# A change to a kernel

A Trainium2 kernel in Tile for eight cores. Each change is traced through the code before it is run; then its result is given, and at the end why.

## The inputs

From the reference program:

~~~python
D_MODEL = 2048
BATCH = 1
SEQ = 256
DEPTH = 2
GRID_W = 64
CTX_LEN = 256
N_MIXERS = 3
EXPAND = 2
D_BRANCH = EXPAND * D_MODEL
FNET_GROUPS = 16
FNET_GROUP_DIM = D_BRANCH // FNET_GROUPS
ATTN_HEAD_DIM = 64
ATTN_Q_HEADS = D_BRANCH // ATTN_HEAD_DIM
ATTN_KV_HEADS = 8
ATTN_GROUP = ATTN_Q_HEADS // ATTN_KV_HEADS
WINDOW = 128
ATTN_BLOCK = 128
ROPE_BASE = 10000.0
GMLP_CHUNK = 128
GMLP_GROUPS = 16
GMLP_GROUP_DIM = D_BRANCH // GMLP_GROUPS
EPS = 1e-6
NEG_INF = -1e30
kernel_name = 'hybrid_fnet_swa_gmlp_prefix_dit'
_drawn_inputs = setup_float32
def setup_float32(seed: int = 0) -> dict:
    key = jax.random.key(0)
    ks = jax.random.split(key, 18)
    n_of = [len(range(m, DEPTH, N_MIXERS)) for m in range(N_MIXERS)]
    kvw2 = 2 * ATTN_KV_HEADS * ATTN_HEAD_DIM
    def nrm(k, shape, s):
        return jax.random.normal(k, shape, jnp.float32) * s
    return {
        'x': nrm(ks[0], (BATCH, SEQ, D_MODEL), 1.0),
        'c': nrm(ks[1], (BATCH, D_MODEL), 1.0),
        'ctx': nrm(ks[2], (BATCH, CTX_LEN, D_MODEL), 1.0),
        'c_ctx': nrm(ks[3], (D_MODEL,), 1.0),
        'norm_g': 1.0 + nrm(ks[4], (DEPTH, D_MODEL), 0.02),
        'ada_w': nrm(ks[5], (DEPTH, D_MODEL, 3 * D_MODEL), 0.5 * D_MODEL ** -0.5),
        'ada_b': nrm(ks[6], (DEPTH, 3 * D_MODEL), 0.02),
        'w_out': nrm(ks[7], (DEPTH, D_BRANCH, D_MODEL), D_BRANCH ** -0.5),
        'fnet_w_in': nrm(ks[8], (n_of[0], D_MODEL, 2 * D_BRANCH), D_MODEL ** -0.5),
        'fnet_w_mix': nrm(ks[9], (n_of[0], FNET_GROUPS, FNET_GROUP_DIM, FNET_GROUP_DIM), FNET_GROUP_DIM ** -0.5),
        'attn_w_in': nrm(ks[10], (n_of[1], D_MODEL, 2 * D_BRANCH + kvw2), D_MODEL ** -0.5),
        'attn_sink': nrm(ks[11], (n_of[1], ATTN_Q_HEADS), 0.5),
        'gmlp_w_in': nrm(ks[12], (n_of[2], D_MODEL, 3 * D_BRANCH), D_MODEL ** -0.5),
        'gmlp_w_s': nrm(ks[13], (n_of[2], GMLP_GROUPS, GMLP_CHUNK, GMLP_CHUNK), GMLP_CHUNK ** -0.5),
        'gmlp_b_s': 1.0 + nrm(ks[14], (n_of[2], GMLP_GROUPS, GMLP_CHUNK), 0.02),
        'gmlp_ln_g': 1.0 + nrm(ks[15], (n_of[2], D_BRANCH), 0.02),
        'gmlp_ln_b': nrm(ks[16], (n_of[2], D_BRANCH), 0.02),
        'final_g': 1.0 + nrm(ks[17], (D_MODEL,), 0.02),
    }
def setup_float32(seed=0):
    import zlib
    import numpy as np
    out = dict(_drawn_inputs(seed))
    spreads = {}
    factors = {'ctx': 4.084, 'norm_g': 8.0, 'ada_b': 4.499, 'attn_sink': 8.0, 'final_g': 2.823}
    for name, (base, spread) in spreads.items():
        noise = np.random.default_rng([zlib.crc32(name.encode()), seed]).standard_normal(out[name].shape)
        drawn = base * np.exp(spread * noise) if base else spread * noise
        out[name] = __import__('jax').numpy.asarray(drawn.astype(out[name].dtype))
    for name, factor in factors.items():
        out[name] = (out[name] * factor).astype(out[name].dtype)
    return out
def setup_inputs():
    return {k: jnp.asarray(v).astype(jnp.bfloat16) for k, v in setup_float32(0).items()}
~~~

## The kernel

This version passes the check below.

~~~python
import numpy as np
import ml_dtypes
import concourse.bass as bass
from concourse import mybir
BF = mybir.dt.bfloat16
HF = mybir.dt.float16
F32 = mybir.dt.float32
FR = mybir.dt.float32r
AF = mybir.ActivationFunctionType
OP = mybir.AluOpType
AXL = mybir.AxisListType
AX = ("core_a", "core_b", "hbm")
GROUPS = [list(range(8))]
EPS = 1e-6
D = 2048
def input_shard_spec():
    return {
        "x": (None, None, None),
        "c": (None, AX),
        "c_ctx": (AX,),
        "ada_w": (None, AX, None),
        "w_out": (None, None, None),
        "fnet_w_mix": (None, AX, None, None),
        "attn_sink": (None, AX),
        "final_g": (AX,),
    }
def _consts():
    n = np.arange(256)
    ang = 2 * np.pi * np.outer(n, n) / 256
    cs = np.concatenate([np.cos(ang) / 16, np.sin(ang) / 16], 1)
    cs = cs.reshape(2, 128, 512).transpose(1, 0, 2).reshape(128, 1024)
    eye = np.eye(128)
    rot = np.zeros((128, 128))
    for j in range(128):
        if j % 32 < 16:
            rot[j + 16, j] = -1.0
        else:
            rot[j - 16, j] = 1.0
    pos = np.arange(256)
    inv = 10000.0 ** (-np.arange(16) / 16)
    ar, ac = (pos // 64)[:, None] * inv, (pos % 64)[:, None] * inv
    full = np.concatenate([ar, ar, ac, ac], 1).T
    full = np.concatenate([full, full], 0)
    cos, sin = np.cos(full), np.sin(full)
    h = np.concatenate([eye, cs, rot, cos, sin], 1).astype(np.float16)
    q = np.arange(128)
    m = np.zeros((128, 2, 128))
    m[:, 0] = np.where(q[None, :] <= q[:, None], 0, -1e30)
    m[:, 1] = np.where(q[None, :] >= q[:, None], 0, -1e30)
    b = np.concatenate([eye, np.ones((128, 128)), m.reshape(128, 256)], 1).astype(ml_dtypes.bfloat16)
    return h, b, eye.astype(np.float32)
def kernel(tc, ins, outs):
    nc = tc.nc
    sync, act, dve, pe, pool = nc.sync, nc.scalar, nc.vector, nc.tensor, nc.gpsimd
    pid = sync.partition_id()
    ch_h, ch_b, ch_f = _consts()
    t_h = nc.inline_tensor(ch_h, name="const_h")
    t_b = nc.inline_tensor(ch_b, name="const_b")
    t_f = nc.inline_tensor(ch_f, name="const_f")
    with (
        tc.sbuf_pool(name="sb", bufs=1) as sb,
        tc.psum_pool(name="ps", bufs=1) as ps,
        tc.manual_schedule(),
    ):
        NB = {"A": 2, "B": 4, "W": 2}
        def psum(tag, shape=(128, 512), dt=F32):
            return ps.tile(list(shape), dt, tag=tag, name="ps" + tag, bufs=NB[tag])
        class Exchanges:
            def __init__(self, outs):
                self.block = tc.collective(replica_groups=GROUPS, shared_outs=[o if isinstance(o, bass.AP) else o[:] for o in outs], sems=len(outs))
                self.cc = self.block.__enter__()
                self.due = []
            def cast(self, out, in_, **kind):
                sem = self.cc.sems[len(self.due)]
                inc = self.cc.remote_dma_broadcast_einops(out, in_, remote_sem=sem, **kind)
                self.due.append((sem, inc, out))
                return self.cc.last_trigger
            def take(self, n):
                sem, inc, out = self.due[n]
                self.cc.wait_inc(sem, inc, acquire=[out])
            def close(self):
                self.block.__exit__(None, None, None)
        AG = "R p f -> S p R f"
        A2A = "R p S f -> S p R f"
        def after(d, o):
            tc.add_manual_dep(d.ins, o.ins.name, mybir.DependencyInfo(mybir.DependencyClass.Sync, mybir.DependencyReason.DATA),
                              reason="leaves the DMA queues to an exchange")
        gate = [None]
        depth = [0]
        big = []
        def load(out, in_, bulk=True):
            d = sync.dma_start(out=out, in_=in_)
            if gate[0] is not None:
                after(d, gate[0])
                gate[0] = None
            if bulk:
                if depth[0] and len(big) >= depth[0]:
                    after(d, big[-depth[0]])
                big.append(d)
            return d
        xt0 = sb.tile([128, 2, 8, 8, 32], HF, tag="w16b", name="XT", bufs=2)
        XT = [[xt0[:, 0], xt0[:, 1]], [sb.tile([128, 8, 8, 32], HF, tag="pr", name="XTc", bufs=2)[:] for _ in range(2)]]
        agot = sb.tile([128, 8, 64], HF, name="agot")
        ex = Exchanges(XT[0] + XT[1] + [agot])
        warm = sb.tile([128, 2], F32, name="warm")
        dve.memset(warm[:], 0.0)
        act.activation(warm[:, 0:1], warm[:, 1:2], AF.Silu)
        zt = sb.tile([128, 512], HF, tag="U", name="zt")
        pool.memset(zt[:], 0.0)
        X = sb.tile([64, D], BF, tag="hT0", name="X")
        load(X[0:32, :], ins["x"][0, bass.ds(pid * 32, 32), :])
        load(X[32:64, :], ins["ctx"][0, bass.ds(pid * 32, 32), :])
        cv = sb.tile([128, 2, 2], BF, name="cv")
        CH = sb.tile([128, ch_h.shape[1]], HF, name="CH")
        CB = sb.tile([128, ch_b.shape[1]], BF, name="CB")
        IDF = sb.tile([128, 128], F32, name="IDF")
        VR = sb.tile([48, 128], BF, name="VR")
        VR2 = sb.tile([10, 128], BF, name="VR2")
        ab, ng = ins["ada_b"], ins["norm_g"]
        with nc.allow_non_contiguous_dma(reason="512 elements"):
            act.dma_start(out=cv[:, :, 0], in_=ins["c"][0, :].rearrange("(k p) -> p k", p=128))
            act.dma_start(out=cv[:, :, 1], in_=ins["c_ctx"][:].rearrange("(k p) -> p k", p=128))
        act.dma_start(out=CH[:, 0:128], in_=t_h[:, 0:128])
        act.dma_start(out=CB[:, 0:256], in_=t_b[:, 0:256])
        act.dma_start(out=VR[0:32, :], in_=ab[0, 0:4096].rearrange("(r f) -> r f", f=128))
        act.dma_start(out=VR[32:48, :], in_=ng[0, :].rearrange("(r f) -> r f", f=128))
        IDH = CH[:, 0:128]
        CS = CH[:, 128:1152].rearrange("p (m f) -> p m f", m=2)
        ROT = CH[:, 1152:1280]
        COS, SIN = CH[:, 1280:1536], CH[:, 1536:1792]
        IDB, ONEB = CB[:, 0:128], CB[:, 128:256]
        MASK = CB[:, 256:512].rearrange("p (b f) -> p b f", b=2)
        ada = ins["ada_w"]
        def load_ada(layer, c0):
            t = sb.tile([128, 2, 1024], BF, tag="ada", name="ada", bufs=6)
            load(t[:], ada[layer, :, c0 : c0 + 1024].rearrange("(k p) f -> p k f", p=128))
            return t
        own = [ab[0:1, bass.ds(pid * 256 + 4096, 256)]]
        own += [ab[1:2, bass.ds(pid * 256 + j * 2048, 256)] for j in range(3)]
        own += [ng[1:2, bass.ds(pid * 256, 256)]]
        w_in, w_at = ins["fnet_w_in"], ins["attn_w_in"]
        adaA = [load_ada(0, c0) for c0 in (0, 1024, 2048, 3072)]
        WU = sb.tile([128, 16, 512], BF, tag="w16a", name="WU")
        WZ = sb.tile([128, 16, 512], BF, tag="w16c", name="WZ")
        def load_cols(dst, w, k0, k1, col):
            n = dst.shape[2]
            load(dst[:, k0:k1, :], w[0, k0 * 128 : k1 * 128, bass.ds(col, n)].rearrange("(k p) f -> p k f", p=128))
        sv = sb.tile([128, 2, 2], HF, name="sv")
        act.activation(sv[:], cv[:], AF.Silu)
        ss = sb.tile([64, 2], F32, name="ss")
        XJ = sb.tile([64, 2, D], HF, tag="hT1", name="XJ")
        XN, junk = XJ[:, 0], XJ[:, 1].bitcast(BF)
        act.activation(junk[:, 0:1024], X[:, 0:1024], AF.Square, accum_out=ss[:, 0:1])
        mh = sb.tile([128, 1], F32, name="mh")
        dve.memset(mh[:], -0.5)
        dve.tensor_tensor_reduce(out=junk[:, 1024:], in0=X[:, 1024:], in1=X[:, 1024:], scale=1.0, scalar=0.0,
                                 op0=OP.mult, op1=OP.add, accum_out=ss[:, 1:2])
        rx = sb.tile([64, 1], F32, name="rx")
        dve.tensor_tensor(out=rx[:], in0=ss[:, 0:1], in1=ss[:, 1:2], op=OP.add)
        dve.tensor_scalar(out=rx[:], in0=rx[:], scalar1=1.0 / D, scalar2=EPS, op0=OP.mult, op1=OP.add)
        pool.tensor_tensor(out=rx[:], in0=rx[:], in1=mh[0:64], op=OP.pow)
        xnT = sb.tile([128, 2, 16, 32], HF, tag="s2a", name="xnT")
        for hf in range(2):
            dve.tensor_scalar(out=XN[:, hf * 1024 : hf * 1024 + 1024], in0=X[:, hf * 1024 : hf * 1024 + 1024],
                              scalar1=rx[:], scalar2=None, op0=OP.mult)
        pts = []
        for hf in range(2):
            pt = psum("B", (128, 8, 64), HF)
            for k in range(8):
                pe.transpose(pt[:, k], XN[:, hf * 1024 + k * 128 : hf * 1024 + k * 128 + 128], IDH[0:64, 0:64])
            pts.append(pt)
            (act.copy, dve.tensor_copy)[hf](xnT[:, 0, hf * 8 : hf * 8 + 8], pt[:, :, 0:32])
        def send_xt(s, hf):
            return ex.cast(XT[s][hf].rearrange("p r k t -> p r (k t)"),
                           xnT[:, s, hf * 8 : hf * 8 + 8].rearrange("p k t -> p (k t)"), repeat=AG)
        send_xt(0, 0)
        send_xt(0, 1)
        def load_z(zp):
            for k in range(0, 16, 8):
                load(WZ[:, k : k + 8, zp * 256 : zp * 256 + 256],
                     w_in[0, k * 128 : k * 128 + 1024, bass.ds(pid * 512 + 4096 + zp * 256, 256)].rearrange("(k p) f -> p k f", p=128))
        def ada_mm(out, tiles, t0, nt):
            for j in range(nt):
                for k in range(2):
                    pe.matmul(out[:, j, :], tiles[:, k, (t0 + j) * 128 : (t0 + j) * 128 + 128], sv[:, k, :],
                              start=(k == 0), stop=(k == 1))
        VT = sb.tile([128, 58], F32, name="VT")
        hT = [sb.tile([128, 16, 256], HF, tag="hT%d" % s, name="hT") for s in range(2)]
        md = sb.tile([128, 2, 16, 2], F32, name="md")
        def ada_mod():
            dve.tensor_reduce(out=md[:].rearrange("p i j v -> p (i j v)"), in_=agot[:].rearrange("p r f -> p f r"),
                              axis=AXL.X, op=OP.add)
            vs = VT[:, 0:16].unsqueeze(2).to_broadcast([128, 16, 2])
            vc = VT[:, 16:32].unsqueeze(2).to_broadcast([128, 16, 2])
            vg = VT[:, 32:48].unsqueeze(2).to_broadcast([128, 16, 2])
            dve.tensor_tensor(out=md[:, 0], in0=md[:, 0], in1=vs, op=OP.add)
            dve.tensor_tensor(out=md[:, 1], in0=md[:, 1], in1=vc, op=OP.add)
            dve.scalar_tensor_tensor(out=md[:, 1], in0=md[:, 1], scalar=1.0, in1=vg, op0=OP.add, op1=OP.mult)
        def make_h(s, hf):
            for kk in range(8):
                o = hT[s][:, hf * 8 + kk, :].rearrange("p (r t) -> p r t", r=8)
                dve.tensor_scalar(out=o, in0=XT[s][hf][:, :, kk, :], scalar1=md[:, 1, hf * 8 + kk, s : s + 1],
                                  scalar2=md[:, 0, hf * 8 + kk, s : s + 1], op0=OP.mult, op1=OP.add)
        vt_ps = psum("W", (128, 48), BF)
        pe.transpose(vt_ps[:], VR[:], IDB[0:48, 0:48])
        act.copy(VT[:, 0:48], vt_ps[:])
        pa = psum("W", (128, 4, 8, 2))
        for i in range(4):
            ada_mm(pa[:, i], adaA[i], 0, 8)
        part = sb.tile([128, 64], HF, name="apart")
        gate[0] = dve.tensor_copy(part[:], pa[:].rearrange("p i j v -> p (i j v)"))
        for k0, k1 in ((0, 2), (2, 4), (4, 8), (8, 12), (12, 14), (14, 16)):
            load_cols(WU, w_in, k0, k1, pid * 512)
        depth[0] = 4
        load_z(0)
        load(CH[:, 128:1152], t_h[:, 128:1152], False)
        WM = sb.tile([128, 2, 2, 256], BF, name="WM")
        for g in range(2):
            load(WM[:, :, g, :], ins["fnet_w_mix"][0, g].rearrange("(t p) d -> p t d", p=128), False)
        load_z(1)
        depth[0] = 3
        CT = sb.tile([128, 2, 256], HF, name="CT")
        ex.cast(agot[:], part[:], repeat=AG)
        for n in range(3):
            ex.take(n)
        pd = psum("A")
        for _ in range(9):
            pe.matmul(pd[:], zt[:, 0:128], zt[:], start=True, stop=True)
        ada_mod()
        make_h(0, 0)
        make_h(0, 1)
        def u_mm(s, pu, k0, k1, fill=None):
            for k in range(k0, k1):
                if fill is not None:
                    next(fill, None)
                for t in range(2):
                    pe.matmul(pu[t][:], hT[s][:, k, t * 128 : t * 128 + 128], WU[:, k, :], start=(k == 0), stop=(k == 15))
        U = [sb.tile([128, 2, 512], HF, tag="U", name="U") for s in range(2)]
        PQ = [sb.tile([128, 2, 2, 256], HF, tag="q8", name="PQ", bufs=2) for s in range(2)]
        SZ = [sb.tile([128, 4, 256], HF, tag="SZ", name="SZ") for s in range(2)]
        Y = [sb.tile([128, 4, 256], HF, tag="Y", name="Y") for s in range(2)]
        def u_ev(s, pu):
            act.copy(U[s][:, 0], pu[0][:])
            (act.copy if s else dve.tensor_copy)(U[s][:, 1], pu[1][:])
        def z_pair(s, zp, mid=None):
            pz = psum("A", (128, 2, 256))
            for i in range(2):
                if i and mid is not None:
                    mid()
                zt = zp * 2 + i
                for k in range(16):
                    pe.matmul(pz[:, i], WZ[:, k, zt * 128 : zt * 128 + 128], hT[s][:, k, :], start=(k == 0), stop=(k == 15))
                if zp:
                    act.activation(SZ[s][:, zt], pz[:, i], AF.Silu)
            if not zp:
                act.activation(SZ[s][:, 0:2], pz[:], AF.Silu)
        def dft(s):
            for g in range(2):
                pp = psum("B", (128, 2, 256))
                for ct in range(2):
                    for m in range(2):
                        c0 = g * 256 + ct * 128
                        pe.matmul(pp[:, ct], U[s][:, m, c0 : c0 + 128], CT[:, m], start=(m == 0), stop=(m == 1))
                act.copy(PQ[s][:, g], pp[:])
        BS = sb.tile([128, 2, 2, 129], F32, name="BS")
        pool.memset(BS[:], 0.0)
        def mix(s):
            for g in range(2):
                pf = psum("B", (128, 2, 256))
                for dt in range(2):
                    c0 = g * 256 + dt * 128
                    for i, cols in enumerate((slice(0, 129), slice(129, 256))):
                        for ct in range(2):
                            pe.matmul(pf[:, dt, cols], M4[:, ct, i, c0 : c0 + 128], PQ[s][:, g, ct, cols], start=(ct == 0), stop=(ct == 1))
                act.copy(BS[:, g, :, 1:128], pf[:, :, 129:256])
                ft = sb.tile([128, 2, 256], HF, tag="w1", name="ft", bufs=7)
                fts.append(ft)
                dve.tensor_tensor(out=ft[:, :, 0:129], in0=pf[:, :, 0:129], in1=BS[:, g], op=OP.add)
                dve.tensor_tensor(out=ft[:, :, 255:128:-1], in0=pf[:, :, 1:128], in1=BS[:, g, :, 1:128], op=OP.subtract)
                if g == 0:
                    gated(s, 0)
        fts = []
        def gated(s, g):
            for i in ((0, 2),) if g == 0 else ((0, 1), (1, 2)):
                o = slice(2 * g + i[0], 2 * g + i[1])
                dve.tensor_tensor(out=Y[s][:, o], in0=fts[2 * s + g][:, i[0] : i[1]], in1=SZ[s][:, o], op=OP.mult)
        M4 = sb.tile([128, 2, 2, 512], HF, name="M4")
        def fold():
            for ct in range(2):
                for i in range(2):
                    pm = psum("B")
                    for k in range(2):
                        pe.matmul(pm[:], CS[:, k, i * 256 + ct * 128 : i * 256 + ct * 128 + 128],
                                  WM[:, k].rearrange("p g d -> p (g d)"), start=(k == 0), stop=(k == 1))
                    act.activation(M4[:, ct, i], pm[:], AF.Copy, scale=1.0 if i == 0 else -1.0)
        xT = sb.tile([128, 2, 512], F32, name="xT")
        def resid():
            for m in range(2):
                px = psum("B", (128, 512), BF)
                for t in range(4):
                    pe.transpose(px[:, t * 128 : t * 128 + 128], XO[:, t, m * 128 : m * 128 + 128], IDB)
                act.copy(xT[:, m], px[:])
        def w_out0(s, m, fill=None, hook=None):
            pps = {}
            def mm(r2, k0, k1):
                if k0 == 0:
                    pps[r2] = psum("AB"[r2 % 2], (128, 2, 256))
                for rr in range(2):
                    c0 = (r2 * 2 + rr) * 256 + m * 128
                    for k in range(k0, k1):
                        if fill is not None and k % 2 == 0:
                            next(fill, None)
                        pe.matmul(pps[r2][:, rr], WO0[k // 2][:, k % 2, c0 : c0 + 128], Y[s][:, k],
                                  start=(rr == 0 and k == 0), stop=(rr == 1 and k == 3))
            def ev(r2):
                (dve.tensor_copy if r2 % 2 else act.copy)(po[s][m][:, r2 * 2 : r2 * 2 + 2], pps[r2][:])
            if m == 0:
                for k0, k1 in ((0, 2), (2, 3), (3, 4)):
                    for r2 in range(2):
                        mm(r2, k0, k1)
                if hook is not None:
                    hook()
                ev(0)
                ev(1)
            for r2 in range(0 if m else 2, 4):
                mm(r2, 0, 4)
                ev(r2)
        pu = [psum("B"), psum("B")]
        u_mm(0, pu, 0, 16)
        u_ev(0, pu)
        WO0 = [sb.tile([128, 2, D], BF, tag="w16b", name="WO0", bufs=2) for _ in range(2)]
        def load_wo0(k):
            load(WO0[k // 2][:, k % 2], ins["w_out"][0, bass.ds(pid * 512 + k * 128, 128), :])
        load_wo0(0)
        load_wo0(1)
        load_wo0(2)
        load_wo0(3)
        for j, src in enumerate(own):
            load(VR2[2 * j : 2 * j + 2, :], src.rearrange("o (r f) -> (o r) f", f=128), False)
        XO = sb.tile([128, 4, 256], BF, tag="s2b", name="XO")
        load(XO[:, 0:2, :], ins["x"][0, :, bass.ds(pid * 256, 256)].rearrange("(t p) f -> p t f", p=128), False)
        load(XO[:, 2:4, :], ins["ctx"][0, :, bass.ds(pid * 256, 256)].rearrange("(t p) f -> p t f", p=128), False)
        for hf in range(2):
            dve.tensor_copy(xnT[:, 1, hf * 8 : hf * 8 + 8], pts[hf][:, :, 32:64])
            send_xt(1, hf)
        pool.tensor_copy(CT[:, :, 0:129], CS[:, :, 0:129])
        pool.tensor_copy(CT[:, :, 129:256], CS[:, :, 257:384])
        ex.take(3)
        ex.take(4)
        ex.close()
        z_pair(0, 0)
        dft(0)
        fold()
        make_h(1, 0)
        make_h(1, 1)
        z_pair(0, 1, lambda: mix(0))
        gated(0, 1)
        ada_g0 = [load_ada(0, 4096), load_ada(0, 5120)]
        ada_s1 = [load_ada(1, 0), load_ada(1, 1024)]
        ada_c1 = [load_ada(1, 2048), load_ada(1, 3072)]
        WKV = sb.tile([128, 16, 128], BF, name="WKV")
        WQ = sb.tile([128, 16, 512], BF, name="WQ")
        with nc.allow_non_contiguous_dma(reason="64 columns"):
            load_cols(WKV[:, :, 0:64], w_at, 0, 16, pid * 64 + 4096)
            load_cols(WKV[:, :, 64:128], w_at, 0, 16, pid * 64 + 4608)
        for k in range(0, 16, 4):
            load_cols(WQ, w_at, k, k + 4, pid * 512)
        load(CH[:, 1152:], t_h[:, 1152:], False)
        load(CB[:, 256:], t_b[:, 256:], False)
        load(IDF[:], t_f[:], False)
        FGB = sb.tile([128, 256], BF, name="FGB")
        load(FGB[:], ins["final_g"][:].unsqueeze(0).to_broadcast([128, 256]), False)
        SK = sb.tile([128, 8], BF, name="SK")
        load(SK[:], ins["attn_sink"][0:1, :].to_broadcast([128, 8]), False)
        x1T = sb.tile([128, 2, 512], F32, name="x1T")
        H1 = [sb.tile([128, 8, 2, 256], HF, tag="hT%d" % s, name="H1") for s in range(2)]
        mo = sb.tile([128, 3, 2, 2], F32, name="mo")
        sqs = [None, None]
        sq8 = [sb.tile([128, 8, 2], F32, tag="sq8", name="sq8", bufs=2) for s in range(2)]
        def ada_fill(out, tiles, step):
            n = 0
            for i, ts in enumerate(tiles):
                for hf in range(2):
                    for j in range(8):
                        for k in range(2):
                            pe.matmul(out[:, i * 16 + hf * 8 + j, :], ts[hf][:, k, j * 128 : j * 128 + 128], sv[:, k, :],
                                      start=(k == 0), stop=(k == 1))
                        n += 1
                        if n % step == 0:
                            yield
        def modulation(pa, part):
            dve.tensor_copy(part[:].rearrange("p s (i f) -> p s i f", i=3),
                            pa[:].rearrange("p (i s t) v -> p s i (t v)", i=3, s=8))
        def modulation2(got):
            dve.tensor_reduce(out=mo[:].rearrange("p i t v -> p (i t v)"), in_=got[:].rearrange("p r f -> p f r"),
                              axis=AXL.X, op=OP.add)
            vb = VT[:, 48:54].rearrange("p (i t) -> p i t", i=3).unsqueeze(3).to_broadcast([128, 3, 2, 2])
            dve.tensor_tensor(out=mo[:], in0=mo[:], in1=vb, op=OP.add)
            vg = VT[:, 56:58].unsqueeze(2).to_broadcast([128, 2, 2])
            dve.scalar_tensor_tensor(out=mo[:, 2], in0=mo[:, 2], scalar=1.0, in1=vg, op0=OP.add, op1=OP.mult)
        def reduce_x1(s, m):
            if m == 0:
                sqs[s] = []
            out = sqs[s]
            if True:
                p = pr[s][m]
                t4 = sb.tile([128, 4, 256], HF, tag="t4", name="t4")
                dve.tensor_tensor(out=t4[:], in0=p[:, 0:4], in1=p[:, 4:8], op=OP.add)
                t2 = sb.tile([128, 2, 256], HF, tag="w1", name="t2", bufs=7)
                dve.tensor_tensor(out=t2[:], in0=t4[:, 0:2], in1=t4[:, 2:4], op=OP.add)
                t1 = sb.tile([128, 256], F32, tag="w1", name="t1", bufs=7)
                dve.tensor_tensor(out=t1[:], in0=t2[:, 0], in1=t2[:, 1], op=OP.add)
                xo = x1T[:, m, s * 256 : s * 256 + 256]
                dve.scalar_tensor_tensor(out=xo, in0=t1[:], scalar=mo[:, 0, m, s : s + 1],
                                         in1=xT[:, m, s * 256 : s * 256 + 256], op0=OP.mult, op1=OP.add)
                sq = sb.tile([128, 256], BF, tag="sq", name="sq", bufs=2)
                act.activation(sq[:], xo, AF.Square)
                out.append(sq)
        def sumsq(s):
            psq = psum("W", (128, 2))
            for t in range(2):
                for m in range(2):
                    pe.matmul(psq[:, t : t + 1], sqs[s][m][:, t * 128 : t * 128 + 128], ONEB[:, 0:1], start=(m == 0), stop=(m == 1))
            sq1 = sb.tile([128, 2], F32, tag="sq1", name="sq1", bufs=2)
            act.copy(sq1[:], psq[:])
            ex.cast(sq8[s][:], sq1[:], repeat=AG)
        def norm_h1(s):
            rs = sb.tile([128, 2], F32, tag="rs", name="rs", bufs=2)
            rr = sb.tile([128, 2], FR, tag="rr", name="rr", bufs=2)
            dve.tensor_reduce(out=rs[:], in_=sq8[s][:].rearrange("p r t -> p t r"), axis=AXL.X, op=OP.add)
            dve.tensor_scalar(out=rs[:], in0=rs[:], scalar1=1.0 / D, scalar2=EPS, op0=OP.mult, op1=OP.add)
            pool.tensor_tensor(out=rr[:], in0=rs[:], in1=mh[:].to_broadcast([128, 2]), op=OP.pow)
            return rr
        def norm_h2(s, rs):
            rinv = psum("W", (128, 256))
            for t in range(2):
                pe.matmul(rinv[:, t * 128 : t * 128 + 128], rs[:, t : t + 1].to_broadcast([128, 128]), IDR[:], start=True, stop=True)
            h1 = sb.tile([128, 2, 256], HF, tag="w1", name="h1", bufs=7)
            for m in range(2):
                t = sb.tile([128, 256], F32, tag="w1", name="h1t", bufs=7)
                dve.scalar_tensor_tensor(out=t[:], in0=x1T[:, m, s * 256 : s * 256 + 256], scalar=mo[:, 2, m, s : s + 1],
                                         in1=rinv[:], op0=OP.mult, op1=OP.mult)
                dve.tensor_scalar(out=h1[:, m], in0=t[:], scalar1=mo[:, 1, m, s : s + 1], scalar2=None, op0=OP.add)
            return ex.cast(H1[s][:].rearrange("p r m n -> p r (m n)"), h1[:].rearrange("p m n -> p (m n)"), repeat=AG)
        po = [[sb.tile([128, 8, 256], HF, tag="pp", name="po", bufs=4) for m in range(2)] for s in range(2)]
        pr = [[sb.tile([128, 8, 256], HF, tag="pr", name="pr", bufs=2) for m in range(2)] for s in range(2)]
        IDR = sb.tile([128, 128], FR, name="IDR")
        got = sb.tile([128, 8, 12], F32, name="agot1")
        part = sb.tile([128, 8, 12], F32, name="apart1")
        ex = Exchanges([pr[0][0], pr[0][1], got, sq8[0], H1[0]])
        pa = psum("W", (128, 48, 2))
        fill = ada_fill(pa, (ada_g0, ada_s1, ada_c1), 1)
        w_out0(0, 0)
        ex.cast(pr[0][0][:], po[0][0][:], rearrange=A2A)
        resid()
        v2_ps = psum("W", (128, 10), BF)
        pe.transpose(v2_ps[:], VR2[:], IDB[0:10, 0:10])
        act.copy(VT[:, 48:58], v2_ps[:])
        w_out0(0, 1, fill)
        ex.cast(pr[0][1][:], po[0][1][:], rearrange=A2A)
        pu = [psum("B"), psum("B")]
        for k in range(8):
            for _ in range(3):
                next(fill, None)
            u_mm(1, pu, k, k + 1, fill)
        for _ in fill:
            pass
        modulation(pa, part)
        ex.cast(got[:], part[:], rearrange=A2A)
        for n in range(3):
            ex.take(n)
        u_mm(1, pu, 8, 16)
        u_ev(1, pu)
        modulation2(got)
        reduce_x1(0, 0)
        reduce_x1(0, 1)
        WZ1 = sb.tile([128, 16, 512], BF, tag="w16a", name="WZ1")
        for k in range(0, 16, 4):
            load_cols(WZ1, w_at, k, k + 4, pid * 512 + 5120)
        ada_g1 = [load_ada(1, 4096), load_ada(1, 5120)]
        z_pair(1, 0)
        dft(1)
        def mid():
            sumsq(0)
            mix(1)
        z_pair(1, 1, mid)
        gated(1, 1)
        pool.tensor_copy(IDR[:], IDF[:])
        ex.take(3)
        dg = norm_h1(0)
        def hook():
            gate[0] = norm_h2(0, dg)
        w_out0(1, 0, hook=hook)
        ex.take(4)
        ex.close()
        WO1 = sb.tile([128, 32, 256], BF, tag="w16c", name="WO1")
        for k in range(0, 32, 8):
            load(WO1[:, k : k + 8], ins["w_out"][1, k * 128 : k * 128 + 1024, bass.ds(pid * 256, 256)].rearrange("(k p) f -> p k f", p=128))
        gotg = sb.tile([128, 8, 4], F32, name="gotg")
        partg = sb.tile([128, 8, 4], F32, name="partg")
        ex = Exchanges([pr[1][0], pr[1][1], gotg, sq8[1], H1[1]])
        ex.cast(pr[1][0][:], po[1][0][:], rearrange=A2A)
        w_out0(1, 1)
        ex.cast(pr[1][1][:], po[1][1][:], rearrange=A2A)
        pa = psum("W", (128, 16, 2))
        fill = ada_fill(pa, (ada_g1,), 1)
        for _ in range(16):
            next(fill, None)
        dve.tensor_copy(partg[:].rearrange("p s f -> p (s f)"), pa[:].rearrange("p j v -> p (j v)"))
        ex.cast(gotg[:], partg[:], rearrange=A2A)
        SKF = sb.tile([128, 8], F32, name="SKF")
        dve.tensor_copy(SKF[:], SK[:])
        NSK = sb.tile([128, 8], F32, name="NSK")
        dve.tensor_scalar(out=NSK[:], in0=SK[:], scalar1=-1.0, scalar2=None, op0=OP.mult)
        KT = sb.tile([128, 512], HF, name="KT")
        VTT = sb.tile([128, 512], HF, name="VTT")
        VA = sb.tile([128, 4, 64], HF, name="VA")
        QR = sb.tile([128, 4, 256], HF, tag="s2b", name="QR")
        SZ1 = sb.tile([128, 4, 256], F32, tag="ada", name="SZ1", bufs=6)
        def rope(dst, src, cos, sin):
            pr_ = psum("W", (128, 256))
            pe.matmul(pr_[:], ROT, src, start=True, stop=True)
            ta = sb.tile([128, 256], HF, tag="w1", name="ropa", bufs=7)
            tb = sb.tile([128, 256], F32, tag="w1", name="ropb", bufs=7)
            dve.tensor_tensor(out=ta[:], in0=src, in1=cos, op=OP.mult)
            dve.tensor_tensor(out=tb[:], in0=pr_[:], in1=sin, op=OP.mult)
            dve.tensor_tensor(out=dst, in0=ta[:], in1=tb[:], op=OP.add)
        kb = sb.tile([128, 256], HF, name="kb")
        def kv(s):
            pk = psum("A" if s else "B", (128, 256))
            for k in range(16):
                pe.matmul(pk[:], WKV[:, k, :], H1[s][:, k // 2, k % 2, :], start=(k == 0), stop=(k == 15))
            n0 = s * 256
            dst = kb[:] if s == 0 else KT[:, n0 : n0 + 256]
            act.copy(dst[0:64], pk[0:64, :])
            act.copy(dst[64:128], pk[0:64, :])
            act.copy(VTT[64:128, n0 : n0 + 256], pk[64:128, :])
        def v_nat(s):
            n0 = s * 256
            pv = psum("W", (128, 2, 64), HF)
            for t in range(2):
                pe.transpose(pv[:, t], VTT[64:128, n0 + t * 128 : n0 + t * 128 + 128], IDH[64:128, 64:128])
            act.copy(VA[:, 2 * s : 2 * s + 2], pv[:])
        qbs = [None] * 4
        def q_mm(p, fill=None):
            pq = psum("A", (128, 256))
            for k in range(16):
                if fill is not None:
                    next(fill, None)
                pe.matmul(pq[:], WQ[:, k, p * 128 : p * 128 + 128], H1[0][:, k // 2, k % 2, :], start=(k == 0), stop=(k == 15))
            qb = sb.tile([128, 256], HF, tag="qb", name="qb", bufs=2)
            act.activation(qb[:], pq[:], AF.Copy, scale=0.125)
            qbs[p] = qb
        def q_rope(p):
            rope(QR[:, p], qbs[p][:], COS, SIN)
        pzs = [None] * 4
        def z1_mm(p, k0=0, k1=16):
            if k0 == 0:
                pzs[p] = psum("A", (128, 256))
            pz = pzs[p]
            for k in range(k0, k1):
                pe.matmul(pz[:], WZ1[:, k, p * 128 : p * 128 + 128], H1[0][:, k // 2, k % 2, :], start=(k == 0), stop=(k == 15))
        ths = [None] * 4
        def z1_tanh(p):
            ths[p] = sb.tile([128, 256], F32, tag="w1", name="th", bufs=7)
            act.activation(ths[p][:], pzs[p][:], AF.Tanh, scale=0.5)
        def z1_ev(p):
            th, pz = ths[p], pzs[p]
            dve.scalar_tensor_tensor(out=SZ1[:, p], in0=th[:], scalar=1.0, in1=pz[:], op0=OP.add, op1=OP.mult)
        GB = sb.tile([128, 256], F32, name="GB")
        X1N = sb.tile([128, 2, 256], F32, tag="U", name="X1N")
        GBF = sb.tile([128, 256], F32, name="GBF")
        X1F = sb.tile([128, 2, 256], F32, tag="SZ", name="X1F")
        gws = []
        def gate1a(gotg):
            g1 = sb.tile([128, 2, 2], F32, name="g1")
            dve.tensor_reduce(out=g1[:].rearrange("p t v -> p (t v)"), in_=gotg[:].rearrange("p r f -> p f r"),
                              axis=AXL.X, op=OP.add)
            gr = sb.tile([128, 2, 2], FR, name="gr")
            dve.tensor_tensor(out=gr[:], in0=g1[:], in1=VT[:, 54:56].unsqueeze(2).to_broadcast([128, 2, 2]), op=OP.add)
            gws.append(gr)
        def gate1b():
            pg = psum("W", (128, 256))
            for m in range(2):
                pe.matmul(pg[:, m * 128 : m * 128 + 128], gws[0][:, m, 0:1].to_broadcast([128, 128]), IDR[:], start=True, stop=True)
            act.copy(GB[:], pg[:])
            natural()
        def gate1c():
            dve.tensor_tensor(out=GBF[:], in0=GB[:], in1=FGB[:], op=OP.mult)
            for t in range(2):
                dve.tensor_tensor(out=X1F[:, t], in0=X1N[:, t], in1=FGB[:], op=OP.mult)
        def natural():
            px = psum("W", (128, 2, 256))
            for m in range(2):
                for t in range(2):
                    pe.transpose(px[:, t, m * 128 : m * 128 + 128], x1T[:, m, t * 128 : t * 128 + 128], IDF[:])
            act.copy(X1N[:], px[:])
        NX = sb.tile([128, 4, 2, 2], F32, name="NX")
        BASE = sb.tile([128, 4, 2, 2, 2], F32, name="BASE")
        for p in range(4):
            dve.tensor_copy(BASE[:, p, 1], SKF[:, 2 * p : 2 * p + 2].unsqueeze(1).to_broadcast([128, 2, 2]))
        PX = [sb.tile([128, 2, 2, 2, 256], HF, tag="pr", name="PX", bufs=2) for _ in range(2)]
        xps = [None] * 4
        def x_mm(p):
            pscs = xps[p] = [psum("B", (128, 2, 256)) for _ in range(2)]
            for b in range(2):
                for e in range(2):
                    rows = slice(64 * e, 64 * e + 64)
                    pe.matmul(pscs[e][:, b], QR[rows, p, b * 128 : b * 128 + 128], KT[rows, 0:256], start=(b == 0), stop=False)
            for b in range(2):
                for e in range(2):
                    pe.matmul(pscs[e][:, b, 128 - 128 * b : 256 - 128 * b], IDB, MASK[:, b], start=False, stop=(b == 1))
        def x_red(p):
            pscs = xps[p]
            mx = sb.tile([128, 2, 2], F32, tag="mx", name="mx", bufs=2)
            for e in range(2):
                dve.tensor_reduce(out=mx[:, :, e], in_=pscs[e][:], axis=AXL.X, op=OP.max)
            dve.tensor_tensor(out=BASE[:, p, 0], in0=mx[:], in1=BASE[:, p, 1], op=OP.max)
            dve.tensor_scalar(out=NX[:, p], in0=BASE[:, p, 0], scalar1=-1.0, scalar2=None, op0=OP.mult)
        def x_exp(p):
            pscs = xps[p]
            for e in range(2):
                for b in range(2):
                    act.activation(PX[p // 2][:, p % 2, e, b], pscs[e][:, b], AF.Exp, bias=NX[:, p, b, e : e + 1])
        cps = [None] * 4
        PD = [None] * 4
        EX = [sb.tile([128, 2, 2, 2], F32, name="EX%d" % p) for p in range(4)]
        def c_mm(p, tag="W"):
            cps[p] = [psum(tag, (128, 2, 256)) for _ in range(2)]
            for b in range(2):
                for e in range(2):
                    rows = slice(64 * e, 64 * e + 64)
                    pe.matmul(cps[p][e][:, b], QR[rows, p, b * 128 : b * 128 + 128], KT[rows, 256:512], start=True, stop=True)
        def c_red(p):
            mc = sb.tile([128, 2, 2], F32, tag="mc", name="mc", bufs=2)
            NM = sb.tile([128, 2, 2], F32, tag="NM", name="NM", bufs=2)
            for e in range(2):
                dve.tensor_reduce(out=mc[:, :, e], in_=cps[p][e][:], axis=AXL.X, op=OP.max)
            dve.scalar_tensor_tensor(out=NM[:], in0=mc[:], scalar=-1.0, in1=NX[:, p], op0=OP.mult, op1=OP.min)
            dve.tensor_tensor(out=EX[p][:], in0=BASE[:, p], in1=NM[:].unsqueeze(1).to_broadcast([128, 2, 2, 2]), op=OP.add)
            NMs[p] = NM
        NMs = [None] * 4
        def c_exp(p):
            NM = NMs[p]
            act.activation(EX[p][:], EX[p][:], AF.Exp)
            PD[p] = sb.tile([128, 2, 8, 128], HF, tag="ada", name="PD", bufs=6)
            PC = PD[p][:, 0].rearrange("p (e b t) k -> p e b (t k)", e=2, b=2)
            for e in range(2):
                for b in range(2):
                    act.activation(PC[:, e, b], cps[p][e][:, b], AF.Exp, bias=NM[:, b, e : e + 1])
        def rescale(p):
            for e in range(2):
                for b in range(2):
                    (pool if p and e else dve).tensor_scalar(out=PD[p][:, 1, e * 2 + b], in0=IDH, scalar1=EX[p][:, 0, b, e : e + 1], scalar2=None, op0=OP.mult)
        Y1 = sb.tile([128, 4, 256], HF, name="Y1")
        YG = [sb.tile([128, 8, 256], HF, tag="pp", name="YG", bufs=4) for p in range(4)]
        PTs = [None] * 4
        def x_tr(p):
            PTs[p] = sb.tile([128, 2, 4, 256], HF, tag="q8", name="PT", bufs=2)
            xts[p] = []
            for e in range(2):
                pst = psum("B", (128, 2, 256))
                xts[p].append(pst)
                for b in range(2):
                    for t in range(2):
                        pe.matmul(pst[:, t, b * 128 : b * 128 + 128], PX[p // 2][:, p % 2, e, b, t * 128 : t * 128 + 128],
                                  PD[p][:, 1, e * 2 + b], start=True, stop=True)
        xts = [None] * 4
        cts = [None] * 4
        def x_ev(p):
            for e in range(2):
                act.copy(PTs[p][:, e, 0:2], xts[p][e][:])
        def c_tr(p):
            PC = PD[p][:, 0].rearrange("p (e b t) k -> p e b t k", e=2, b=2)
            pst = psum("A", (128, 2, 2, 256), HF)
            for e in range(2):
                for b in range(2):
                    for t in range(2):
                        pe.transpose(pst[:, e, t, b * 128 : b * 128 + 128], PC[:, e, b, t], IDH)
            cts[p] = pst
        def c_ev(p):
            (dve.tensor_copy if p == 0 else act.copy)(PTs[p][:, :, 2:4], cts[p][:])
        def values(p):
            PT = PTs[p]
            pv = psum("A", (128, 512))
            pov, pdn = pv[:, 0:256], pv[:, 256:260]
            for b in range(2):
                for e in range(2):
                    for kt in range(4):
                        pe.matmul(pdn[:, b * 2 + e : b * 2 + e + 1], PT[:, e, kt, b * 128 : b * 128 + 128], ONEB[:, 0:1],
                                  start=(kt == 0), stop=(kt == 3))
            for kt in range(4):
                for e in range(2):
                    rows = slice(64 * e, 64 * e + 64)
                    pe.matmul(pov[rows, :], VA[:, kt], PT[:, e, kt], start=(kt == 0), stop=(kt == 3))
            den = sb.tile([128, 4], F32, tag="den", name="den", bufs=2)
            dve.tensor_tensor(out=den[:], in0=EX[p][:, 1].rearrange("p b e -> p (b e)"), in1=pdn, op=OP.add)
            rd = sb.tile([128, 4], HF, tag="rd", name="rd", bufs=2)
            with nc.allow_low_precision(reason="a factor of the fp16 result"):
                dve.reciprocal(rd[:], den[:])
            num = sb.tile([128, 256], F32, tag="w1", name="num", bufs=7)
            dve.scalar_tensor_tensor(out=num[:], in0=pov, scalar=0.5, in1=SZ1[:, p], op0=OP.mult, op1=OP.mult)
            return rd, num, pv
        def scaled(p, rd, num, pv):
            prb = pv[:, 256:512]
            for b in range(2):
                for e in range(2):
                    pe.matmul(prb[64 * e : 64 * e + 64, b * 128 : b * 128 + 128], rd[:, b * 2 + e : b * 2 + e + 1].to_broadcast([128, 64]), IDH, start=True, stop=True)
            dve.tensor_tensor(out=Y1[:, p], in0=num[:], in1=prb, op=OP.mult)
            ex.cast(YG[p][:], Y1[:, p], repeat=AG)
        pw = []
        def w_out1(p, ts=(0, 1)):
            if not pw:
                pw.extend([psum("W", (128, 256)), psum("W", (128, 256))])
            for t in ts:
                for r in range(8):
                    pe.matmul(pw[t][:], YG[p][:, r, t * 128 : t * 128 + 128], WO1[:, r * 4 + p, :],
                              start=(p == 0 and r == 0), stop=(p == 3 and r == 7))
        act.activation(warm[:, 0:1], warm[:, 1:2], AF.Exp)
        kv(0)
        q_mm(0)
        rope(KT[:, 0:256], kb[:], COS, SIN)
        v_nat(0)
        q_mm(1)
        ex.take(0)
        reduce_x1(1, 0)
        q_rope(0)
        q_mm(2)
        ex.take(1)
        reduce_x1(1, 1)
        q_rope(1)
        ex.take(2)
        gate1a(gotg)
        q_mm(3)
        sumsq(1)
        ex.take(3)
        q_rope(2)
        dg = norm_h1(1)
        z1_mm(0)
        q_rope(3)
        z1_tanh(0)
        norm_h2(1, dg)
        x_mm(0)
        x_red(0)
        z1_mm(1)
        z1_ev(0)
        z1_tanh(1)
        x_exp(0)
        x_mm(1)
        x_red(1)
        z1_ev(1)
        gate1b()
        x_exp(1)
        x_mm(2)
        x_red(2)
        ex.take(4)
        ex.close()
        XF = [sb.tile([128, 8, 256], BF, tag="w16b", name="XF", bufs=2) for t in range(2)]
        S8 = [sb.tile([128, 8, 1], F32, tag="S8", name="S8", bufs=2) for t in range(2)]
        ex = Exchanges(YG + [XF[0], S8[0], XF[1], S8[1]])
        kv(1)
        x_exp(2)
        x_mm(3)
        c_mm(0)
        c_red(0)
        c_exp(0)
        z1_mm(2)
        x_red(3)
        z1_tanh(2)
        x_exp(3)
        c_mm(1, "B")
        rescale(0)
        z1_ev(2)
        c_red(1)
        z1_mm(3, 0, 8)
        v_nat(1)
        x_tr(0)
        c_tr(0)
        x_ev(0)
        c_mm(2)
        c_exp(1)
        c_ev(0)
        rescale(1)
        z1_mm(3, 8, 16)
        z1_tanh(3)
        c_red(2)
        x_tr(1)
        z1_ev(3)
        v0 = values(0)
        x_ev(1)
        c_tr(1)
        c_exp(2)
        rescale(2)
        scaled(0, *v0)
        c_ev(1)
        c_mm(3, "B")
        c_red(3)
        x_tr(2)
        x_ev(2)
        c_tr(2)
        v1 = values(1)
        c_exp(3)
        ex.take(0)
        rescale(3)
        w_out1(0, (0,))
        scaled(1, *v1)
        c_ev(2)
        x_tr(3)
        c_tr(3)
        x_ev(3)
        v2 = values(2)
        c_ev(3)
        act.activation(warm[:, 0:1], warm[:, 1:2], AF.Sqrt)
        w_out1(0, (1,))
        scaled(2, *v2)
        ex.take(1)
        v3 = values(3)
        w_out1(1, (0,))
        scaled(3, *v3)
        w_out1(1, (1,))
        gate1c()
        ex.take(2)
        w_out1(2, (0,))
        ex.take(3)
        w_out1(3, (0,))
        w_out1(2, (1,))
        w_out1(3, (1,))
        XG = sb.tile([128, 2, 256], BF, tag="t4", name="XG")
        s2 = sb.tile([128, 2], F32, name="s2")
        st = sb.tile([128, 2], F32, name="st")
        ep = sb.tile([128, 1], F32, name="ep")
        dve.memset(ep[:], EPS)
        def x2_cast(t):
            tg = sb.tile([128, 256], F32, tag="w1", name="tg", bufs=7)
            dve.tensor_tensor(out=tg[:], in0=pw[t][:], in1=GBF[:], op=OP.mult)
            dve.tensor_tensor(out=XG[:, t], in0=tg[:], in1=X1F[:, t], op=OP.add)
            ex.cast(XF[t][:], XG[:, t], repeat=AG)
        def x2_sumsq(t):
            X2 = sb.tile([128, 256], F32, tag="w1", name="X2", bufs=7)
            dve.tensor_tensor(out=X2[:], in0=pw[t][:], in1=GB[:], op=OP.mult)
            dve.tensor_tensor(out=X2[:], in0=X2[:], in1=X1N[:, t], op=OP.add)
            act.activation(X2[:], X2[:], AF.Square, accum_out=s2[:, t : t + 1])
            ex.cast(S8[t][:], s2[:, t : t + 1], repeat=AG)
        def root(t):
            ex.take(4 + t * 2 + 1)
            dve.tensor_reduce(out=st[:, t : t + 1], in_=S8[t][:].rearrange("p r o -> p o r"), axis=AXL.X, op=OP.add)
            act.activation(st[:, t : t + 1], st[:, t : t + 1], AF.Sqrt, bias=ep[:], scale=1.0 / D)
        def finish(t):
            dve.reciprocal(st[:, t : t + 1], st[:, t : t + 1])
            ex.take(4 + 2 * t)
            XOUT = sb.tile([128, 8, 256], BF, tag="pr", name="XOUT", bufs=2)
            for h in range(2):
                o, i = XOUT[:, h * 4 : h * 4 + 4], XF[t][:, h * 4 : h * 4 + 4]
                dve.tensor_scalar(out=o, in0=i, scalar1=st[:, t : t + 1], scalar2=None, op0=OP.mult)
                (act if h else sync).dma_start(out=outs[0][0, t * 128 : t * 128 + 128, h * 1024 : h * 1024 + 1024],
                                               in_=o.rearrange("p r f -> p (r f)"))
        x2_cast(0)
        x2_sumsq(0)
        x2_cast(1)
        root(0)
        x2_sumsq(1)
        finish(0)
        root(1)
        finish(1)
        ex.close()
~~~

## The check

Each version is built for the chip and then run in the instruction-level simulator with its race detector on. The run must end, and the outputs must be finite and agree with the reference within bounds. A version can fail by a data race, a semaphore race, a deadlock, NaN or inf, wrong values, a read of memory that it has not written, or a refusal by the build. The simulator fills memory that was never written with NaN and refuses most reads of bytes that still belong to an earlier tile. Tile gives a tile its slot at its first write; tiles of one tag take their slots in the order in which the code first writes them, while other ready work may be reordered; a deadlock over slots is found when the kernel is built.

## Change 1, to the kernel above

~~~diff
--- before.py
+++ after.py
@@ -489,19 +489,19 @@
         ex.take(3)
         dg = norm_h1(0)
         def hook():
-            gate[0] = norm_h2(0, dg)
+            norm_h2(0, dg)
         w_out0(1, 0, hook=hook)
         ex.take(4)
         ex.close()
-        WO1 = sb.tile([128, 32, 256], BF, tag="w16c", name="WO1")
-        for k in range(0, 32, 8):
-            load(WO1[:, k : k + 8], ins["w_out"][1, k * 128 : k * 128 + 1024, bass.ds(pid * 256, 256)].rearrange("(k p) f -> p k f", p=128))
         gotg = sb.tile([128, 8, 4], F32, name="gotg")
         partg = sb.tile([128, 8, 4], F32, name="partg")
         ex = Exchanges([pr[1][0], pr[1][1], gotg, sq8[1], H1[1]])
         ex.cast(pr[1][0][:], po[1][0][:], rearrange=A2A)
         w_out0(1, 1)
-        ex.cast(pr[1][1][:], po[1][1][:], rearrange=A2A)
+        gate[0] = ex.cast(pr[1][1][:], po[1][1][:], rearrange=A2A)
+        WO1 = sb.tile([128, 32, 256], BF, tag="w16c", name="WO1")
+        for k in range(0, 32, 8):
+            load(WO1[:, k : k + 8], ins["w_out"][1, k * 128 : k * 128 + 1024, bass.ds(pid * 256, 256)].rearrange("(k p) f -> p k f", p=128))
         pa = psum("W", (128, 16, 2))
         fill = ada_fill(pa, (ada_g1,), 1)
         for _ in range(16):
@@ -719,86 +719,86 @@
         act.activation(warm[:, 0:1], warm[:, 1:2], AF.Exp)
         kv(0)
         q_mm(0)
+        ex.take(0)
+        reduce_x1(1, 0)
+        ex.take(1)
+        reduce_x1(1, 1)
         rope(KT[:, 0:256], kb[:], COS, SIN)
         v_nat(0)
         q_mm(1)
-        ex.take(0)
-        reduce_x1(1, 0)
+        sumsq(1)
+        ex.take(2)
+        gate1a(gotg)
         q_rope(0)
         q_mm(2)
-        ex.take(1)
-        reduce_x1(1, 1)
+        ex.take(3)
+        dg = norm_h1(1)
         q_rope(1)
-        ex.take(2)
-        gate1a(gotg)
+        x_mm(0)
+        norm_h2(1, dg)
         q_mm(3)
-        sumsq(1)
-        ex.take(3)
         q_rope(2)
-        dg = norm_h1(1)
+        x_red(0)
+        x_mm(1)
+        q_rope(3)
+        x_exp(0)
+        gate1b()
         z1_mm(0)
-        q_rope(3)
+        x_red(1)
         z1_tanh(0)
-        norm_h2(1, dg)
-        x_mm(0)
-        x_red(0)
-        z1_mm(1)
         z1_ev(0)
-        z1_tanh(1)
-        x_exp(0)
-        x_mm(1)
-        x_red(1)
-        z1_ev(1)
-        gate1b()
         x_exp(1)
-        x_mm(2)
-        x_red(2)
         ex.take(4)
         ex.close()
         XF = [sb.tile([128, 8, 256], BF, tag="w16b", name="XF", bufs=2) for t in range(2)]
         S8 = [sb.tile([128, 8, 1], F32, tag="S8", name="S8", bufs=2) for t in range(2)]
         ex = Exchanges(YG + [XF[0], S8[0], XF[1], S8[1]])
         kv(1)
-        x_exp(2)
-        x_mm(3)
+        x_mm(2)
         c_mm(0)
         c_red(0)
+        z1_mm(1)
         c_exp(0)
-        z1_mm(2)
+        rescale(0)
+        x_red(2)
+        x_tr(0)
+        z1_tanh(1)
+        x_ev(0)
+        z1_ev(1)
+        c_mm(1)
+        x_exp(2)
+        c_red(1)
+        z1_mm(2, 0, 8)
+        c_tr(0)
+        c_ev(0)
+        c_exp(1)
+        x_mm(3)
+        z1_mm(2, 8, 16)
+        v_nat(1)
+        rescale(1)
         x_red(3)
         z1_tanh(2)
         x_exp(3)
-        c_mm(1, "B")
-        rescale(0)
         z1_ev(2)
-        c_red(1)
-        z1_mm(3, 0, 8)
-        v_nat(1)
-        x_tr(0)
-        c_tr(0)
-        x_ev(0)
         c_mm(2)
-        c_exp(1)
-        c_ev(0)
-        rescale(1)
-        z1_mm(3, 8, 16)
+        x_tr(1)
+        x_ev(1)
+        c_red(2)
+        z1_mm(3)
+        v0 = values(0)
         z1_tanh(3)
-        c_red(2)
-        x_tr(1)
         z1_ev(3)
-        v0 = values(0)
-        x_ev(1)
         c_tr(1)
+        scaled(0, *v0)
+        c_ev(1)
         c_exp(2)
         rescale(2)
-        scaled(0, *v0)
-        c_ev(1)
-        c_mm(3, "B")
-        c_red(3)
+        c_mm(3)
         x_tr(2)
         x_ev(2)
+        c_red(3)
+        v1 = values(1)
         c_tr(2)
-        v1 = values(1)
         c_exp(3)
         ex.take(0)
         rescale(3)
~~~

### Trace

1. The hunks, in the diff's order.
   - `hook` no longer sets `gate[0]`; it only calls `norm_h2(0, dg)`.
   - The `WO1` tile (tag `w16c`) and its four loads move from before the third `Exchanges` to after the `pr[1][1]` cast, and that cast's return value becomes `gate[0]`.
   - In the attention stage, `reduce_x1(1, ·)`, `sumsq(1)`, `gate1a`, `norm_h1(1)`, `norm_h2(1)`, the `q_rope`s, `x_*` and `gate1b` are reordered around the takes (tags W, A, B, `qb`, `w1`, `pr`).
   - `z1_mm(1)`, `x_mm(2)` and `x_red(2)` now run after `ex.close()`.
   - The `c_*`, `x_*`, `z1_*`, `values` and `scaled` calls of heads 0 to 3 are reordered; `c_mm(1)` and `c_mm(3)` lose tag "B" and use W.

2. Gate. Is `gate[0]` still an instruction that `after` can use? `norm_h2` returned `ex.cast(...)`, which is `self.cc.last_trigger`; the new value is the same kind of object. The hook runs inside `w_out0(1, 0)`, and no `load` lies between it and the new assignment, so nothing loses its gate in between. The first `WO1` load takes the gate and clears it; all four follow `big[-3]`. The trigger needs `po[1][1]`, written by `w_out0(1, 1)`, which needs `WO0` and `Y[1]`, both loaded or computed without any later sync DMA. No cycle forms.

3. `WO1` slot. Who last used `w16c`? `WZ`, last read by `z_pair(1, 1)`, which precedes. Its first reader is `w_out1(0, (0,))`, far below the loads. Loading inside an open exchange already occurs with `WU`, whose gate is a DVE copy, and with `WZ1`. The write remains before its reads, with a tracked dependency.

4. Exchange numbering. `take(n)` indexes `due` by cast order. Casts are `pr[1][0]` 0, `pr[1][1]` 1, `gotg` 2, `sumsq(1)` 3, `norm_h2(1)` 4. Takes run 0, 1, 2, 3, 4. `sumsq(1)` is cast before `take(2)` and hence before `take(3)`; `norm_h2` is cast before `take(4)`. Every wait has its producer earlier in the same program on all cores, so a remote wait cannot close a loop. The index and output pairs are unchanged.

5. Data order at the start. `reduce_x1(1, 0)` follows `take(0)` and `reduce_x1(1, 1)` follows `take(1)`. `sumsq(1)` follows both and finds two entries in `sqs[1]`. `gate1a` follows `take(2)`, and `gate1b` follows `gate1a`, so `gws[0]` exists. `norm_h2(1, dg)` uses `x1T` for s=1, already written. `x_mm(0)` needs the roped `KT[:, 0:256]` and `QR[:, 0]`; both `rope` and `q_rope(0)` precede it. `x_mm(1)` follows `q_rope(1)`, and `x_mm(2)` and `x_mm(3)` follow all ropes.

6. `qb` has two slots. Writes and last reads alternate as q0, q1, rope0, q2, rope1, q3, rope2, rope3. The third write follows the last read of the first, and the fourth follows `q_rope(1)`. It closes.

7. Tag W, two banks. Up to `gate1b` each tile (rope, `v_nat(0)`, `sumsq`, rope, rope, `rinv`, rope, rope, `pg`, `px`) is evacuated in the same helper. Then `c_mm(0)` takes both banks; `c_red(0)` and `c_exp(0)` release them before `c_mm(1)`, which now needs W. `c_red(1)` and `c_exp(1)` precede `v_nat(1)`, whose ACT copy precedes `c_mm(2)`. `c_exp(2)` precedes `c_mm(3)`, and `c_exp(3)` precedes the first `w_out1`, which takes the two `pw`. No request for W precedes the last reader of the banks it needs.

8. Tag B, four banks. `kv(0)` is evacuated by its own copies. x0 takes two and x1 two; `x_exp(0)` and `x_exp(1)` both precede `x_mm(2)`. With x2 held, `x_tr(0)` takes the other two, and `x_ev(0)` frees them. `x_exp(2)` precedes `x_mm(3)`; `x_exp(3)` precedes `x_tr(1)`. `x_ev(1)` precedes `x_tr(2)`, and `x_ev(2)` precedes `x_tr(3)`. At most four are live at once.

9. Tag A, two banks, the place where interleaving could jam. The sequence is q0 to q3, z0, kv1, z1, z2, ct0, z3, pv0, ct1, pv1, ct2. z1 reuses z0's bank after `z1_ev(0)`; z2 reuses kv1's after its copies; ct0 reuses z1's after `z1_ev(1)`. z3 follows `z1_ev(2)`, and pv0 follows `c_ev(0)`. ct1 arrives while pv0 is held until `scaled(0)`, but `z1_ev(3)` lies before `c_tr(1)`, so z3's bank is free. pv1 follows `scaled(0)`; ct2 follows `c_ev(1)`. The later ct3 follows `c_ev(2)`, and pv2 follows `scaled(1)`. No engine reaches a blocked write whose release is behind it.

10. SBUF reuse. `PX` shares `pr` (two slots) with `pr[1][0]` and `pr[1][1]`; both reductions now precede `x_exp(0)`, and `x_exp(2)` comes after the close. `PT` (`q8`, two): PT2 is first written by `x_ev(2)`, after `values(0)` read PT0; PT3 by `x_ev(3)`, after `values(1)`. `NM` (two): each `c_exp(p)` precedes `c_red(p+1)`. `ada` has six slots for `SZ1` plus four `PD`, once `ada_g1` has been read by the fill. `w1` (seven): at most `num`, one `th` and a few temporaries coexist.

11. Reads against producers per head. `c_red(p)` needs `NX` and `BASE` from `x_red(p)`: x_red(0) to x_red(3) each precede the matching `c_red`. `rescale(p)` follows `c_exp(p)`. `x_tr(p)` follows both `rescale(p)` and `x_exp(p)`: for p=0 rescale is directly above, for p=1 well above, for p=2 `rescale(2)` stands before `c_mm(3)`. `c_tr(p)` follows `c_exp(p)`. `values(0)` needs `VA` from `v_nat(1)`, `PT0` from `x_ev(0)` and `c_ev(0)`, and `SZ1[:, 0]`: all precede. `values(1)` needs `x_ev(1)`, `c_ev(1)` and `z1_ev(1)`: all precede. `c_mm(0)` follows `kv(1)`.

12. PSUM hazards. Could moving `c_mm` to W put two row tiles in one bank? The Trainium skill's page on PSUM says that writes from different row tiles into one bank at once are an error. `c_mm` still gives each e its own tile, hence its own bank, so both e streams stay apart. The split `z1_mm(2, 0, 8)` and `z1_mm(2, 8, 16)` starts only at k=0 and stays alone in its bank; `c_tr(0)` goes to the other A bank, so no `first_mm` clears its bits.

13. Forecast. The riskiest access is `c_tr(1)` taking an A bank while pv0 is open; `z1_ev(3)` above it closes it. Next is the new gate inside the open exchange, closed by its unchanged type and by a trigger that needs no later load. No fault was found, so the version is expected to pass.

Verdict before the run: it passes the check (chance of passing: 88 in 100).

### Result

The version passed the check.

## Why change 1 passed

A near version deadlocked:

~~~text
concourse.bass_interp.DeadlockException: Deadlock detected!
Tile psA_1621 (needed by I-1622, InstMatmult from kernel.py::679) is waiting for a slot of tag 'A' of pool 'ps' (bufs=2); all of that tag's slots are held by psA_1573, psA_1590.
If the tiles on a line above must be live at the same time, raise bufs= for their tag or give some of them another tag.
Core 0, ins I-1623, InstMatmult from kernel.py::679 deadlocked waiting for instruction I-1622, InstMatmult from kernel.py::679 to start in instruction I-1623
Core 0, ins I-1624, InstMatmult from kernel.py::679 deadlocked waiting for instruction I-1623, InstMatmult from kernel.py::679 to start in instruction I-1624
[cut]
~~~

From that version to this one:

~~~diff
--- before.py
+++ after.py
@@ -787,11 +787,11 @@
         z1_mm(3)
         v0 = values(0)
+        z1_tanh(3)
+        z1_ev(3)
         c_tr(1)
         scaled(0, *v0)
         c_ev(1)
         c_exp(2)
-        z1_tanh(3)
         rescale(2)
-        z1_ev(3)
         c_mm(3)
         x_tr(2)
~~~

The tightest place is tag A, with `NB` giving it 2 banks. `z1_mm(3)` takes one bank and `values(0)` takes the other, `pv`. `c_tr(1)` then asks for a third tile, so one of the two must be released by work that does not sit behind `c_tr(1)`.

`pv` cannot be that one. Its last reader is in `scaled(0, *v0)`, whose matmuls come after `c_tr(1)` on the same PE queue. The `pz` bank of head 3 is released by `z1_ev(3)`. Here `z1_tanh(3)` and `z1_ev(3)` stand before `c_tr(1)`. On DVE `z1_ev(3)` follows the vector work of `values(0)` and older vector work, all of whose matmuls stand ahead of `c_tr(1)` on PE; on ACT the tanh precedes `c_ev(1)`.

In the near version the tanh stood after `c_ev(1)` and `c_exp(2)`, and `z1_ev(3)` after `scaled(0, *v0)`. Both releases then waited on `c_tr(1)`. The message gives tag 'A', `bufs=2`, holders psA_1573 and psA_1590, and waiting tile psA_1621; line 679 is the transpose in `c_tr`, and the 16 matmuls of `z1_mm(3)` fill the gap from 1573 to 1590, so these are z1 of head 3, `pv` of head 0 and the `pst` of `c_tr(1)`.

Under `tc.manual_schedule()`, which keeps each engine's instructions in the order written, the rule follows from the message and the printed tile rules: a slot must be freed by work that waits on nothing queued behind the request.

On a chip. No chip run of this version is shown, and a pass in the simulator leaves that open.

The trace in hindsight. Step 9 decided it: it names `z1_ev(3)` before `c_tr(1)` while pv0 is held, one of the two lines that separate the near version; it does not name the other, `z1_tanh(3)`. Its list of A tiles recounts correctly, as do the W, B and `qb` orders in steps 6 to 8.

Step 11 is false in one phrase: for p=0 "rescale is directly above". The printed order is `rescale(0)`, `x_red(2)`, `x_tr(0)`; the dependency still holds.

The pass settles in the simulator the doubts about the moved `WO1` gate in steps 2 and 3 and the exchange numbering in step 4. The `w1` count in step 10, "a few temporaries", was not added up; the build's success settles it.

To carry over. When a hand-scheduled reorder places a PSUM request while all slots of its tag are held, check that at least one holder's last reader, and everything ahead of that reader on its engine, does not depend on work queued behind the request.
